# A change to a kernel

A Trainium2 kernel in raw Bass. Each change is traced through the code before it is run; then its result is given, and at the end why.

## The inputs

From the reference program:

~~~python
D_MODEL = 1024
BATCH = 1
SEQ = 512
DEPTH = 2
N_META = 16
BLOCK = 128
EPS = 1e-6
FOX_HEADS = 8
FOX_HEAD_DIM = 64
MLA_HEADS = 8
MLA_Q_RANK = 256
MLA_KV_RANK = 128
MLA_NOPE_DIM = 64
MLA_ROPE_DIM = 32
MLA_V_DIM = 64
ROPE_THETA = 10000.0
SWA_Q_HEADS = 8
SWA_KV_HEADS = 2
SWA_HEAD_DIM = 64
WINDOW = 128
N_BRANCH = 3
BRANCH_WIDTH = FOX_HEADS * FOX_HEAD_DIM
D_FF = 2816
CONV_WIDTH = 3
IN_SPLITS = (FOX_HEADS * FOX_HEAD_DIM, FOX_HEADS * FOX_HEAD_DIM, FOX_HEADS * FOX_HEAD_DIM, FOX_HEADS,
             MLA_Q_RANK, MLA_KV_RANK, MLA_ROPE_DIM,
             SWA_Q_HEADS * SWA_HEAD_DIM, SWA_KV_HEADS * SWA_HEAD_DIM, SWA_KV_HEADS * SWA_HEAD_DIM,
             N_BRANCH * D_MODEL)
IN_WIDTH = sum(IN_SPLITS)
kernel_name = 'hybrid_fox_mla_swa_convffn'
_drawn_inputs = setup_inputs
def setup_inputs(seed: int = 0) -> dict:
    key = jax.random.key(seed)
    ks = jax.random.split(key, 23)
    f32 = jnp.float32
    nrm = lambda k, shape, s: jax.random.normal(k, shape, f32) * s
    gain = lambda k, shape: 1.0 + 0.1 * jax.random.normal(k, shape, f32)
    return {
        'x': nrm(ks[0], (BATCH, SEQ, D_MODEL), 1.0),
        'meta_tokens': nrm(ks[1], (N_META, D_MODEL), 1.0),
        'norm1_g': gain(ks[2], (DEPTH, D_MODEL)),
        'w_in': nrm(ks[3], (DEPTH, D_MODEL, IN_WIDTH), D_MODEL ** -0.5),
        'fox_forget_b': 3.0 + 0.1 * jax.random.normal(ks[4], (DEPTH, FOX_HEADS), f32),
        'fox_q_g': gain(ks[5], (DEPTH, FOX_HEAD_DIM)),
        'fox_k_g': gain(ks[6], (DEPTH, FOX_HEAD_DIM)),
        'mla_q_a_g': gain(ks[7], (DEPTH, MLA_Q_RANK)),
        'mla_w_q_up': nrm(ks[8], (DEPTH, MLA_Q_RANK, MLA_HEADS * (MLA_NOPE_DIM + MLA_ROPE_DIM)), MLA_Q_RANK ** -0.5),
        'mla_kv_a_g': gain(ks[9], (DEPTH, MLA_KV_RANK)),
        'mla_w_kv_up': nrm(ks[10], (DEPTH, MLA_KV_RANK, MLA_HEADS * (MLA_NOPE_DIM + MLA_V_DIM)), MLA_KV_RANK ** -0.5),
        'mla_q_g': gain(ks[11], (DEPTH, MLA_NOPE_DIM + MLA_ROPE_DIM)),
        'mla_k_g': gain(ks[12], (DEPTH, MLA_NOPE_DIM + MLA_ROPE_DIM)),
        'swa_q_g': gain(ks[13], (DEPTH, SWA_HEAD_DIM)),
        'swa_k_g': gain(ks[14], (DEPTH, SWA_HEAD_DIM)),
        'swa_sinks': nrm(ks[15], (DEPTH, SWA_Q_HEADS), 0.5),
        'w_branch': nrm(ks[16], (DEPTH, N_BRANCH, BRANCH_WIDTH, D_MODEL), BRANCH_WIDTH ** -0.5),
        'w_o': nrm(ks[17], (DEPTH, D_MODEL, D_MODEL), D_MODEL ** -0.5),
        'norm2_g': gain(ks[18], (DEPTH, D_MODEL)),
        'ffn_w_up': nrm(ks[19], (DEPTH, D_MODEL, 2 * D_FF), D_MODEL ** -0.5),
        'ffn_conv_w': nrm(ks[20], (DEPTH, CONV_WIDTH, 2 * D_FF), CONV_WIDTH ** -0.5),
        'ffn_conv_b': nrm(ks[21], (DEPTH, 2 * D_FF), 0.02),
        'ffn_w_down': nrm(ks[22], (DEPTH, D_FF, D_MODEL), D_FF ** -0.5),
    }
def setup_inputs(seed=0):
    import zlib
    import numpy as np
    out = dict(_drawn_inputs(seed))
    spreads = {}
    factors = {'fox_forget_b': 31.056,
     'mla_q_a_g': 4.684,
     'mla_kv_a_g': 2.97,
     'mla_q_g': 4.521,
     'mla_k_g': 4.714,
     'swa_q_g': 2.956,
     'swa_k_g': 2.999,
     'swa_sinks': 26.602,
     'ffn_conv_b': 2.684,
     'fox_k_g': 3.095}
    for name, (base, spread) in spreads.items():
        noise = np.random.default_rng([zlib.crc32(name.encode()), seed]).standard_normal(out[name].shape)
        drawn = base * np.exp(spread * noise) if base else spread * noise
        out[name] = jnp.asarray(drawn.astype(out[name].dtype))
    for name, factor in factors.items():
        out[name] = (out[name] * factor).astype(out[name].dtype)
    return out
~~~

## The kernel

This version passes the check below. Parts that the changes do not touch are left out, as marked.

~~~python
import concourse.bass as bass
import numpy as np
from concourse import mybir
F32 = mybir.dt.float32
F32R = mybir.dt.float32r
ALU = mybir.AluOpType
ACT = mybir.ActivationFunctionType
P = 128
D = 1024
DEPTH = 2
SEQ = 512
META = 16
T = META + SEQ
TH = T // 2
TK = T + 2
KD = D // P
HEADS = 8
HD = 64
ROPE = 32
MQ = HD + ROPE
D_FF = 2816
FT = D_FF // P
EPS = 1e-6
NEG = -1.0e30
BIG = 3.0e38
PAIRS = HEADS // 2
KT = SEQ // P
MAX_PLACE = (None, 0, 2, 1)
FOX, MLA, SWA = range(3)
JOBS = [(FOX, p) for p in range(PAIRS)] + [(SWA, p) for p in range(PAIRS)] + [(MLA, p) for p in range(PAIRS)]
FIRST_JOB = {FOX: 0, SWA: PAIRS, MLA: 2 * PAIRS}
SWA_PAIRS = (0, 2, 1, 3)
SWA_HEADS = [2 * p + e for p in SWA_PAIRS for e in range(2)]
BLK = 8
CW = BLK * P
RAW, SPLIT = 2, 3
AHEAD = 2
OT_RING = 6
G_RING = 4
PT_RING = 3
ZERO_FIRST = [0, 2, 4, 6]
ZERO_STEP = 2
OFF = np.cumsum([0, 512, 512, 512, 8, 256, 128, 32, 512, 128, 128])
O_FQ, O_FK, O_FV, O_FF, O_CQ, O_CKV, O_KR, O_SQ, O_SK, O_SV, O_GATE = (int(v) for v in OFF)
PC_N1, PC_N2 = 0, 8
PC_FQ, PC_FK, PC_QA, PC_KVA, PC_MQ, PC_MK, PC_SQ, PC_SK, PC_MKN = 16, 17, 18, 20, 21, 22, 23, 24, 25
GAINS = 26
PC_FB = 26
PC_SINK = 27
PC_SB = 35
PC_CW = 43
PC_CB = PC_CW + 3 * 2 * FT
PC_ALL = PC_CB + 2 * FT
WIDE = 528
SWM = META + 2 * P
CC_ID = 0
CC_ONE = CC_ID + P
CC_PAIR = CC_ONE + P
CC_GF = CC_PAIR + P
CC_ZERO = CC_GF + GAINS
CC_FIRST = CC_ZERO + 1
CC_WIDE = CC_FIRST
CC_SWM = CC_WIDE + WIDE
CC_BAND = CC_SWM + SWM
CC_TRI = CC_BAND + 1
CC_T0 = CC_BAND + 2 * P
ENDS_K, ENDS_Q, TAIL = META + 1, META + 2, 32
CC_ENDS = CC_T0 + SEQ
CC_ALL = CC_ENDS + 2 * 2 * ENDS_Q
FILL_W = 66
CC_CS = CC_ALL
CC_STORED = CC_CS + T
MEAN_OF = {"fq": HD, "fk": HD, "sq": HD, "sk": HD, "cq": 2 * P, "ckv": P, "mq": MQ, "mk": MQ}
NORMED = ("fq", "fk", "sq", "sk", "cq", "ckv", "mq", "mk")
BLOCKS = {"ff": KD, "fq": KD, "fk": KD, "fv": KD, "cq": KD, "ckv": KD, "sq": KD, "sk": KD, "sv": KD,
          "mq": 2, "mk": 1, "mv": 1, "g": KD, "y": PAIRS}
G_STORED_IN_H = {4: 0, 5: 1, 6: 4, 7: 5}
Y_LAST = [4, 5, 6, 7, 0, 1, 2, 3]
STAT_LAG = 2
NORM_LAG = 4
RS_LEAD = 14
BEGIN = [66, 100, 127, 158, 194, 224, 255, 284, 325, 355, 388, 424]
ORDER = 'gF0 fk0 fv0 fq1 gF2 fk1 fq2 fk2 fv1 fv2 fq3 gF1 fk3 sq0 fv3 gF3 sk sq1 sq2 sv gF6 yF1 gF4 sq3 gF5 yF0 cq0 cq1 gF7 yF2 yF4 ckv yF5 yF6 mq1 yF3 mv0 mq0 yF7 gS0 mk0 gS1 mv1 mq2 gS3 gS2 mq3 yS1 mk1 gS5 mq4 yS0 mv2 gS4 mq5 yS2 mk2 gS6 mq6 yS3 gS7 yS4 mq7 yS5 mk3 gM0 gM5 mv3 yS6 yS7 gM6 gM1 gM4 gM2 gM7 gM3'
M_LEAD = 25
M_STEP = 2.0
NT_LEAD = 4
ST_HEAD = 7
PV_LAG = 3
ST_END = 10
ZEROS = 4
ZERO_AT = 17
FIRST_STAT = 1
FIRST_LEAD = 15
FIRST_STEP = 0.7
START = [9, 18, 10, 24, 14, 22, 15]
LAG = {('dve', 'M'): 1, ('act', 'O'): -1, ('pool', 'high'): 1, ('act', 'head copy'): 1, ('dve', 'rope'): 3, ('dve', 'join'): 3, ('act', 'high'): 1, ('act', 'layer stat'): 2, ('pe', 'RS'): -1, ('pool', 'extras2'): -4, ('pool', 'zero low'): -3, ('pe', 'PVM'): -1, ('pe', 'PV'): -1, ('act', 'VE'): -1, ('act', 'RS'): -2, ('pe', 'layer stat'): 3, ('dve', 'rope2'): 3, ('act', 'rope'): -2, ('sp', 'extras'): -3, ('dve', 'MM'): 0, ('dve', 'decay'): -3, ('pool', 'head copy'): 1, ('act', 'PVM'): -2, ('pe', 'M'): 1, ('act', 'decay'): 2, ('dve', 'decay2'): 1, ('act', 'STM'): -1, ('act', 'ST'): -1, ('pool', 'ones'): -3, ('dve', 'turn'): 2, ('pe', 'NT'): 1, ('dve', 'recip'): -2, ('dve', 'heads'): -1, ('pool', 'zero values'): 1, ('dve', 'layer stat'): -2, ('act', 'tanh'): 2, ('pool', 'extras'): -4, ('pe', 'MM'): 1}
NUDGE = {}
LATE = {'sk': 3, 'cq': 8, 'fv': 1, 'fq': 1, 'mq': 1, 'mv': 0, 'fk': 0, 'mk': 2, 'sv': 1, 'ckv': 3, 'sq': 1}
# ... lines 99 to 119 left out
    for window in range(2):
# ... lines 121 to 125 left out
    def factor(n, extra=1.0):
        return -extra / (2.0 * n)
# ... lines 128 to 136 left out
def position_rows():
    out = np.zeros((1 + HEADS, 2, TK), np.float32)
    out[0, 0] = 1.0
    out[0, 1, 0:T] = np.arange(T)
    for h, head in enumerate(SWA_HEADS):
        slope = 2.0 ** -(head + 1)
        out[1 + h, 0, 1:T + 1] = slope * np.arange(T)
        out[1 + h, 1, 1:T + 1] = -slope
    return out
class Signal:
    def __init__(self, nc, name, counts):
        self.sem = nc.alloc_semaphore(name)
        self.name, self.n = name, 0
        self.known = counts[name] if counts else None
        self.marks = {}
    def tick(self, key, by=1):
        self.n += by
        self.marks[key] = self.n
        return by
    def at(self, *key):
        return self.known[key] if self.known else 1
class Tile:
    def __init__(self, kind, m, i):
        self.kind, self.m, self.i = kind, m, i
        self.nk = BLOCKS[kind]
        self.slot = i % 2
        self.freed = None
        self.joint = None
        self.n = None
        self.raw = None
def label(step):
    return " ".join(f"{x.kind}{x.m}" if isinstance(x, Tile) else str(x) for x in step if not isinstance(x, dict))
def mixer_plan():
    tiles, order, start, end = [], [], {}, {}
    def tile(kind, m=0):
        t = Tile(kind, m, len(tiles))
        tiles.append(t)
        return t
    def run(*ts):
        for t in ts:
            for k in range(t.nk):
                order.append((t, k))
# ... lines 179 to 193 left out
        for before, after in zip(mine, mine[1:]):
# ... lines 195 to 197 left out
    def put(i, rank, *step):
        events.append((i, rank, len(events), step))
    def place(step):
        return step + ({"bank": None, "before": []},)
# ... lines 202 to 294 left out
    for engine in ("pe", "dve", "act", "pool", "sp"):
# ... lines 296 to 346 left out
PLAN = weight_plan(mixer_plan()["order"])
CHUNKS = DEPTH * len(PLAN) // BLK
assert len(PLAN) % BLK == 0
def build(nc, W, H, PRM, CST, POS, OUT, SCR, counts):
    plan = mixer_plan()
    tiles, order = plan["tiles"], plan["order"]
    LB = len(PLAN)
    at = [(nc.sbuf_base + 63) // 64 * 64]
    def sb(name, shape, dt=F32, offset=None):
        size = int(np.prod(shape[1:])) * 4
        if offset is None:
            offset = at[0]
            at[0] += (size + 31) // 32 * 32
        return nc.alloc_sbuf_tensor_at(name, shape, dt, offset=offset)
    xh = sb("xh", [P, KD, T], F32R)
    xl = sb("xl", [P, KD, T], F32R)
    raw = sb("raw", [P, RAW, CW])
# ... lines 364 to 390 left out
    gq = sb("gq", [P, T])
# ... lines 392 to 396 left out
    at[0] = act_at
# ... lines 398 to 400 left out
    at[0] = mixer_end
    rawt = sb("rawt", [P, 3, T])
# ... lines 403 to 430 left out
    ps = [nc.alloc_psum_tensor(f"ps{i}", [P, 1024], F32) for i in range(4)]
# ... lines 432 to 437 left out
    CENTRE = 512 - TH
    SLOTS = (2, 3, 0, 1)
    DN_SLOTS = (2, 3, 0, 1, 0, 1, 2, 3)
    def full(slot):
        return ps[slot][:, CENTRE:CENTRE + T]
    def last_bank(m):
        return ps[SLOTS[m // 2]][:, m % 2 * 512:m % 2 * 512 + SEQ]
    def half(slot, j):
        return ps[slot][:, CENTRE + j * TH:CENTRE + (j + 1) * TH]
    signals = []
    def S(name):
        s = Signal(nc, name, counts)
        signals.append(s)
        return s
    s_first = nc.alloc_semaphore("first_constants_loaded")
    s_cst = nc.alloc_semaphore("constants_loaded")
    s_cs = nc.alloc_semaphore("turns_loaded")
    s_prm = nc.alloc_semaphore("params_loaded")
    s_hin = [nc.alloc_semaphore(f"input_loaded{i}") for i in range(KD // 2)]
    s_out = nc.alloc_semaphore("output_stored")
    s_raw = [nc.alloc_semaphore(f"chunk_loaded{i}") for i in range(RAW)]
    s_hi = nc.alloc_semaphore("chunk_high_part")
    s_lo = nc.alloc_semaphore("chunk_split")
    s_start = nc.alloc_semaphore("chunk_started")
    ready_made = S("small_tiles_ready")
    tile_ready = S("tile_ready")
    residual_updated = S("residual_updated")
    residual_squared = S("residual_squared")
    sum_ready = S("sum_squares_ready")
    high_ready = S("high_part_ready")
    low_ready = S("low_part_ready")
    copied = S("tile_copied")
    squared = S("tile_squared")
    squares_joined = S("latent_squares_joined")
    stat_ready = S("statistic_ready")
    guess_ready = S("rsqrt_guess_ready")
    stat_copied = S("statistic_copied")
    layer_scale = S("layer_scale_ready")
    values_scaled = S("values_scaled")
    raw_taken = S("tile_scaled_down")
    query_turned = S("query_turned")
    rope_copied = S("rope_key_copied")
    rope_scaled = S("rope_key_scaled")
    key_filled = S("key_filled")
    gate_taken = S("gate_copied")
    values_tail = S("values_tail_transposed")
    values_ended = S("values_tail_placed")
    stat_taken = S("statistic_taken")
    normed = S("tile_normed")
    logit_taken = S("decay_logit_taken")
    decay_logit = S("decay_logit")
    decay_log1p = S("decay_log1p")
    decay_ready = S("decay_rows_ready")
    rope_squared = S("rope_key_squared")
    rope_stat = S("rope_key_statistic_ready")
    rope_summed = S("rope_key_sum_copied")
# ... lines 494 to 565 left out
    def value_set(br, p):
        return value_sets.index({FOX: f"fv{p}", SWA: f"sv{p % 2}", MLA: f"mv{p}"}[br])
    def last_job(v):
        return max(j for j, (br, p) in enumerate(JOBS) if value_set(br, p) == v)
    def ot_at(j):
        return j % OT_RING
# ... lines 572 to 590 left out
    def two_groups(row, by, n):
        return bass.AP(row.tensor, row.offset, [row.ap[0], [by, 2], [1, n]])
    def rows_of(br, e):
        if br == MLA:
            return slice(0, MQ), slice(0, MQ + 1)
        if e == 0:
            return slice(0, HD + 2), slice(0, MQ + 1)
        return slice(0, P), slice(0, P)
    def head_rows(br, e):
        return slice(0, MQ) if br == MLA else slice(e * HD, (e + 1) * HD)
    def key_tile(br, t):
        if br == SWA:
            q0 = META if t == 0 else P * t - 2
            return P * t, P, q0, min(T - q0, SEQ if t == 0 else 2 * P)
        q0 = max(META, P * t)
        return 1 + P * t, P, q0, T - q0
    ST_ITEMS = [(e, t) for e in range(2) for t in range(KT)]
    def pt_slot(j, e, t):
        return (j * 2 * KT + e * KT + t) % PT_RING
    def pt_before(j, e, t):
        i = j * 2 * KT + e * KT + t - PT_RING
        return None if i < 0 else (i // (2 * KT), *ST_ITEMS[i % (2 * KT)])
# ... lines 613 to 625 left out
    def gate_tile(m):
        br, d = m
        if br == FOX:
            return merged[:, d, :]
        if br == MLA and d in G_STORED_IN_H:
            return h[:, G_STORED_IN_H[d], :]
        i = d if br == SWA else KD + d
        return gsb[:, i % G_RING, :]
    def gate_before(m):
        br, d = m
        if br == FOX or (br == MLA and d in G_STORED_IN_H):
            return None
        i = (d if br == SWA else KD + d) - G_RING
        return (SWA, i) if 0 <= i < KD else None
    def rows_filled(l, i):
        s, key = (zeroed, (0, 0)) if l == 0 and i == 0 else (filled[i], (l,))
        return s.sem, s.at(*key)
    block = nc.Block()
    with block as blk:
        @blk.sync
        def _(sp):
            def load(n):
                if n >= CHUNKS:
                    return
                if n >= RAW:
                    sp.wait_ge(s_lo, n - RAW + 1)
                sp.dma_start(raw[:, n % RAW, :], W[n, :, :]).then_inc(s_raw[n % RAW], 16)
            def advance(l, i):
                n = l * LB + i
                if n % BLK == 0:
                    load(n // BLK + AHEAD + RAW)
# ... lines 657 to 666 left out
            for l in range(DEPTH):
# ... lines 668 to 704 left out
                last = len(JOBS) - 1
                sp.wait_ge(scores_ready.sem, scores_ready.at(l, last, 1, KT - 1))
                if l > 0:
                    sp.wait_ge(spilled.sem, spilled.at(l - 1))
# ... lines 709 to 726 left out
        def _(pool):
            began = {"last": None}
            def settled():
                if began["last"]:
                    sem, n = began["last"]
                    pool.wait_ge(sem, n)
            def chunk_low(c):
                if c >= CHUNKS:
                    return
                pool.wait_ge(s_hi, c + 1)
                settled()
                for a in range(0, CW, CW // 4):
                    part = slice(a, a + CW // 4)
                    ins = nc.gpsimd.tensor_tensor(wl[c % SPLIT][:, part], raw[:, c % RAW, part],
                                                  wh[c % SPLIT][:, part].bitcast(F32), ALU.subtract)
                ins.then_inc(s_lo, 1)
                began["last"] = (s_lo, c + 1)
            def advance(l, i):
                n = l * LB + i
                if n % BLK == 0:
                    chunk_low(n // BLK + AHEAD)
            def fill(t, lo, hi, i, e, c0, c1, value, by=1):
                settled()
                dst = t[lo:hi, i, e, c0:c1:by]
                ins = nc.gpsimd.tensor_copy(dst, unit[lo:hi, value:value + 1].broadcast_to([hi - lo, (c1 - c0 + by - 1) // by]))
                ins.then_inc(pool_step.sem, pool_step.tick(("fill", pool_step.n)))
                began["last"] = (pool_step.sem, pool_step.n)
# ... lines 754 to 757 left out
            def zero(i, n):
                t, lo, hi, e, c0, c1, value, by = fills[n]
                fill(t, lo, hi, i, e, c0, c1, value, by)
            nc.gpsimd.memset(unit[:, 0:1], 0.0)
            nc.gpsimd.memset(unit[:, 1:2], 1.0).then_inc(pool_step.sem, pool_step.tick(("unit",)))
            began["last"] = (pool_step.sem, pool_step.n)
# ... lines 764 to 769 left out
            for l in range(DEPTH):
                n_blocks = 0
                for s in plan["pool"]:
# ... lines 773 to 775 left out
                    elif s[0] == "first zero":
                        if l == 0 and s[1] == 0:
                            for lo, hi, n, value in ((0, P, 0, 0), (HD, HD + 2, 0, 1), (32, 34, 1, 1), (MQ, MQ + 1, 2, 1), (0, 1, 3, 1)):
# ... lines 779 to 781 left out
                                if value == 0:
                                    dst = dst.rearrange("p a b -> p (a b)")
                                nc.gpsimd.tensor_copy(dst, src).then_inc(patterned.sem, patterned.tick((value, n)))
                                began["last"] = (patterned.sem, patterned.at(value, n))
                    elif s[0] == "zero values":
# ... lines 787 to 791 left out
                        began["last"] = (pool_step.sem, pool_step.n)
# ... lines 793 to 797 left out
                            began["last"] = (pool_step.sem, pool_step.n)
                            settled()
                        nc.gpsimd.memset(vt[:, 0:1], 0.0).then_inc(pool_step.sem, pool_step.tick((l, "values")))
                        began["last"] = (pool_step.sem, pool_step.n)
# ... lines 802 to 813 left out
                    elif s[0] == "extras":
                        j = s[1]
                        if j >= 2:
                            pool.wait_ge(scores_ready.sem, scores_ready.at(l, j - 2, 1, KT - 1))
                            fill(xq, 0, 1, j % 2, 1, 0, T, 0)
                            settled()
# ... lines 820 to 835 left out
                            began["last"] = (pool_step.sem, pool_step.n)
# ... lines 837 to 840 left out
                                began["last"] = (pool_step.sem, pool_step.n)
                        settled()
                        pool.sem_inc(extras_placed.sem, extras_placed.tick((l, j)))
                    elif s[0] == "ones":
                        j = s[1]
                        pool.wait_ge(scores_ready.sem, scores_ready.at(l, j - 2, 1, KT - 1))
                        fill(xk, MQ, MQ + 1, j % 2, 1, 0, TK, 1)
                        settled()
# ... lines 849 to 861 left out
                                began["last"] = (query_low.sem, query_low.n)
# ... lines 863 to 872 left out
                                began["last"] = (key_low.sem, key_low.n)
# ... lines 874 to 878 left out
                            began["last"] = (key_low.sem, key_low.n)
# ... lines 880 to 886 left out
                                began["last"] = (latent_ready.sem, latent_ready.n)
# ... lines 888 to 893 left out
                            began["last"] = (latent_ready.sem, latent_ready.n)
# ... lines 895 to 901 left out
                            began["last"] = (query_low.sem, query_low.n)
# ... lines 903 to 911 left out
                                began["last"] = (key_low.sem, key_low.n)
# ... lines 913 to 918 left out
                        began["last"] = (heads_low.sem, heads_low.n)
# ... lines 920 to 922 left out
        def _(act):
            def copy(out, in_):
                return nc.scalar.activation(out, in_, ACT.Copy)
            table = {"now": None}
            def logarithms():
                if table["now"] != "ln":
                    nc.scalar.preload_act_table_set("natural_log_exp_and_others")
                    table["now"] = "ln"
            def follows(ins):
                ins.then_inc(act_step.sem, act_step.tick(("a", act_step.n)))
                act.wait_ge(act_step.sem, act_step.n)
            def guess_root(n, bias):
                follows(nc.scalar.activation(square[:, :], ssum[:, :], ACT.Ln, scale=1.0 / n, bias=bias))
                follows(nc.scalar.activation(rstd[:, :], square[:, :], ACT.Exp, scale=-0.5))
                return nc.scalar.activation(square[:, :], rstd[:, :], ACT.Square)
            def rsqrt_guess(key, slot, n):
                act.wait_ge(stat_ready.sem, stat_ready.at(*key))
                copy(ssum[:, :], full(slot)).then_inc(stat_copied.sem, stat_copied.tick(key))
                act.wait_ge(stat_copied.sem, stat_copied.at(*key))
                return guess_root(n, epsb[:, 0:1])
            act.dma_start(prm[:, :, :], PRM[:, :, :]).then_inc(s_prm, 16)
            logarithms()
            def high_input(l, k):
                nc.scalar.activation(xh[:, k, :], h[:, k, :], ACT.Identity,
                                     scale=prm[:, l, PC_N1 + k:PC_N1 + k + 1]).then_inc(
                    high_ready.sem, high_ready.tick((l, "n1", k)))
# ... lines 949 to 955 left out
            for l in range(DEPTH):
                for s in plan["act"]:
# ... lines 958 to 963 left out
                    elif s[0] == "done":
                        t = s[1]
                        if t.kind in NORMED:
# ... lines 967 to 969 left out
                            if t.kind == "mq":
                                nc.scalar.activation(sq[0:MQ, t.n % 2, :], full(t.slot)[0:MQ, :],
                                                     ACT.Square).then_inc(squared.sem, squared.tick((l, t.i)))
                            else:
                                for before in raw_before[t.i]:
                                    act.wait_ge(raw_taken.sem, raw_taken.at(l, before))
                                copy(rawt[:, t.raw, :], full(t.slot)).then_inc(copied.sem, copied.tick((l, t.i)))
                                nc.scalar.activation(sq[:, t.n % 2, :], full(t.slot),
                                                     ACT.Square).then_inc(squared.sem, squared.tick((l, t.i)))
                        elif t.kind == "ff":
                            act.wait_ge(tile_ready.sem, tile_ready.at(l, t.i))
# ... lines 981 to 1033 left out
                    elif s[0] == "high":
# ... lines 1035 to 1038 left out
                        if j is not None:
                            if j >= 2:
                                act.wait_ge(scores_ready.sem, scores_ready.at(l, j - 2, 1, KT - 1))
                            else:
                                act.wait_ge(*rows_filled(l, j))
                            if l > 0 and j < 2:
                                act.wait_ge(spilled.sem, spilled.at(l - 1))
                        if t.kind in ("fq", "sq", "fk"):
                            act.wait_ge(raw_taken.sem, raw_taken.at(l, t.i))
                            dst, high, a = (xk, key_high, 1) if t.kind == "fk" else (xq, query_high, 0)
                            for e in range(2):
                                own = slice(e * HD, (e + 1) * HD)
                                copy(dst[own, j % 2, e, a:a + T], here[own, :]).then_inc(high.sem, high.tick((l, j, e)))
                            for e in range(2):
                                own, other = slice(e * HD, (e + 1) * HD), slice((1 - e) * HD, (2 - e) * HD)
# ... lines 1054 to 1081 left out
                    elif s[0] == "kfill":
                        j, e = s[1], s[2]
                        i, kv = j % 2, JOBS[j][1] % 2
                        src = slice(kv * HD, (kv + 1) * HD)
                        act.wait_ge(scores_ready.sem, scores_ready.at(l, j - 2, 1, KT - 1))
                        act.wait_ge(key_low.sem, key_low.at(l, "sk"))
                        own, other = slice(e * HD, (e + 1) * HD), slice((1 - e) * HD, (2 - e) * HD)
                        copy(xk[own, i, e, 1:T + 1], skh[src, :].bitcast(F32))
                        copy(yk[own, i, e, 1:T + 1], skh[src, :].bitcast(F32))
                        copy(yk[other, i, e, 1:T + 1], skl[src, :].bitcast(F32)).then_inc(
                            key_filled.sem, key_filled.tick((l, j)))
                    elif s[0] == "head copy":
# ... lines 1094 to 1106 left out
                        copy(rope_sum[:, j * TH:(j + 1) * TH], banks[place["bank"]][:, 0:TH]).then_inc(
                            rope_summed.sem, rope_summed.tick((l, j)))
                    elif s[0] in ("VT", "VE"):
                        t, second, place = s[1], s[2], s[3]
                        n = value_sets.index(f"{t.kind}{t.m}") + second
                        last = s[0] == "VE"
                        ready = values_tail if last else values_transposed
                        act.wait_ge(ready.sem, ready.at(l, n))
                        act.wait_ge(zeroed.sem, zeroed.at(l, "values"))
                        if n >= 2:
                            j = last_job(n - 2)
                            act.wait_ge(product_done.sem, product_done.at(l, j, 1, KT - 1))
                        window = t.kind == "sv"
                        dst = vx[:, n % 2, :, :].rearrange("p t (c f) -> p t c f", f=HD)
                        src = banks[place["bank"]].rearrange("p (t c f) -> p t c f", c=2, f=HD)
                        for e in range(2):
                            c = second if window else e
                            if last:
                                ins = copy(dst[TAIL:TAIL + ENDS_K, KT, 2 * e, :], src[0:ENDS_K, 0, c, :])
                            else:
                                copy(dst[0:ENDS_K, KT, 2 * e, :], src[0:ENDS_K, 0, c, :])
                                ins = copy(dst[:, 0:KT, 2 * e, :], src[:, 0:KT, c, :])
                        if last:
                            ins.then_inc(values_ended.sem, values_ended.tick((l, t.kind, t.m, second)))
                        else:
                            ins.then_inc(values_placed.sem, values_placed.tick((l, t.kind, t.m, second)))
                    elif s[0] == "NT":
                        j, place = s[1], s[2]
                        br, p = JOBS[j]
                        bank = banks[place["bank"]]
                        act.wait_ge(shift_transposed.sem, shift_transposed.at(l, j))
                        for e in range(2):
                            row = 0 if br != MLA and e == 1 else MQ
                            copy(xq[row:row + 1, j % 2, e, META:META + 3 * P], bank[32 * e:32 * e + 1, 0:3 * P])
                            copy(xq[row:row + 1, j % 2, e, META + 3 * P:T],
                                 bank[HD + 32 * e:HD + 32 * e + 1, P:2 * P])
                            ins = copy(xq[row:row + 1, j % 2, e, 0:META], bank[HD + 32 * e:HD + 32 * e + 1, 0:META])
                        ins.then_inc(shift_placed.sem, shift_placed.tick((l, j)))
                    elif s[0] == "STM":
# ... lines 1146 to 1150 left out
                        bank = banks[s[2]["bank"]]
                        src = bank[0:ENDS_K, 0:2 * HD].rearrange("p (e c) -> p e c", c=HD)
                        if br == SWA:
                            for e in range(2):
                                c = PC_SB + 2 * p + e
                                nc.scalar.activation(ptm[0:ENDS_K, e, 0:ENDS_Q], src[:, e, 0:ENDS_Q], ACT.Exp,
                                                     bias=prm[0:ENDS_K, l, c:c + 1])
                        else:
# ... lines 1159 to 1191 left out
                    elif s[0] == "O":
                        j, e = s[1], s[2]
                        act.wait_ge(product_done.sem, product_done.at(l, j, e, KT - 1))
                        own, other = slice(e * HD, (e + 1) * HD), slice((1 - e) * HD, (2 - e) * HD)
                        act.wait_ge(meta_heads_copied.sem, meta_heads_copied.at(l, j))
# ... lines 1197 to 1202 left out
                def square_residual(which, k):
                    act.wait_ge(residual_updated.sem, residual_updated.at(l, which, k))
                    if k >= 2:
                        act.wait_ge(sum_ready.sem, sum_ready.at(l, which, k - 2))
                    nc.scalar.activation(hsq[:, k % 2, :], h[:, k, :], ACT.Square).then_inc(
                        residual_squared.sem, residual_squared.tick((l, which, k)))
# ... lines 1209 to 1242 left out
        def _(pe):
            def weights(n):
                c = n // BLK
                if n % BLK == 0:
                    pe.wait_ge(s_lo, c + 1)
                a = n % BLK * P
                return wh[c % SPLIT][:, a:a + P], wl[c % SPLIT][:, a:a + P]
            def gemm(n, slot, x_hi, x_lo, first, last, skip=0):
                a_hi, a_lo = weights(n)
                parts = [(half(slot, 0)[:, skip:TH], slice(skip, TH)), (half(slot, 1), slice(TH, T))]
                for j, (out, sl) in enumerate(parts):
                    a = nc.tensor.matmul(out, a_hi, x_hi[:, sl], start=first, stop=False)
                    if n % BLK == 0 and j == 0:
                        a.then_inc(s_start, 1)
                    nc.tensor.matmul(out, a_hi, x_lo[:, sl], start=False, stop=False)
                for out, sl in parts:
                    ins = nc.tensor.matmul(out, a_lo, x_hi[:, sl], start=False, stop=last)
                return ins
            def gemm_in_bank(n, out, x_hi, x_lo, first, last):
                a_hi, a_lo = weights(n)
                a = nc.tensor.matmul(out, a_hi, x_hi, start=first, stop=False)
                if n % BLK == 0:
                    a.then_inc(s_start, 1)
                nc.tensor.matmul(out, a_hi, x_lo, start=False, stop=False)
                return nc.tensor.matmul(out, a_lo, x_hi, start=False, stop=last)
            def stat(slot, rhs, lhs, first=True, last=True):
                for j in range(2):
                    ins = nc.tensor.matmul(half(slot, j), lhs, rhs[:, j * TH:(j + 1) * TH], start=first, stop=last)
                return ins
            def bank_free(l, place):
                for name, key in place["before"]:
                    pe.wait_ge(by_name[name].sem, by_name[name].at(l, *key))
            for l in range(DEPTH):
# ... lines 1276 to 1279 left out
                for s in plan["pe"]:
# ... lines 1281 to 1315 left out
                    elif s[0] == "stat":
                        t = s[1]
                        pe.wait_ge(squared.sem, squared.at(l, t.i))
                        if t.kind == "mq":
                            pe.wait_ge(query_turned.sem, query_turned.at(l, t.i))
                        if t.kind == "cq":
                            pe.wait_ge(squares_joined.sem, squares_joined.at(l))
# ... lines 1323 to 1339 left out
                        nc.tensor.matmul(banks[place["bank"]][:, 0:TH], ones[ROPE:HD, :],
                                         krr[ROPE:HD, j * TH:(j + 1) * TH], start=True, stop=True).then_inc(
                            rope_stat.sem, rope_stat.tick((l, j)))
                    elif s[0] in ("VT", "VE"):
# ... lines 1344 to 1356 left out
                        else:
                            a = c0 + SEQ
                            nc.tensor.transpose(bank[0:ENDS_K, 0:P], vt[:, a:a + ENDS_K], ident).then_inc(
                                values_tail.sem, values_tail.tick((l, n)))
                    elif s[0] in ("M", "MM"):
# ... lines 1362 to 1443 left out
                    elif s[0] == "PVM":
# ... lines 1445 to 1448 left out
                        if kind == "sv" and m == 1:
                            m, second = 0, 1
                        pe.wait_ge(values_placed.sem, values_placed.at(l, kind, m, second))
                        pe.wait_ge(values_ended.sem, values_ended.at(l, kind, m, second))
                        pe.wait_ge(meta_probs_ready.sem, meta_probs_ready.at(l, j))
                        bank_free(l, place)
# ... lines 1455 to 1460 left out
                    elif s[0] == "PV":
# ... lines 1462 to 1466 left out
                        if t == 0:
                            kind, m, second = value_sets[v][0:2], int(value_sets[v][2]), 0
                            if kind == "sv" and m == 1:
                                m, second = 0, 1
                            pe.wait_ge(values_placed.sem, values_placed.at(l, kind, m, second))
                            pe.wait_ge(values_ended.sem, values_ended.at(l, kind, m, second))
                            if e == 1:
                                pe.wait_ge(heads_copied.sem, heads_copied.at(l, j, 0))
# ... lines 1475 to 1481 left out
                pe.wait_ge(shift_placed.sem, shift_placed.at(l, len(JOBS) - 1))
                pe.wait_ge(probs_ready.sem, probs_ready.at(l, len(JOBS) - 1, 1, KT - 1))
                pe.wait_ge(heads_copied.sem, heads_copied.at(l, len(JOBS) - 1, 1))
                pe.wait_ge(meta_heads_copied.sem, meta_heads_copied.at(l, len(JOBS) - 1))
# ... lines 1486 to 1550 left out
        def _(dve):
            def high_part(c):
                if c >= CHUNKS:
                    return
                dve.wait_ge(s_raw[c % RAW], 16 * (c // RAW + 1))
                if c >= SPLIT:
                    dve.wait_ge(s_start, c - SPLIT + 2)
                nc.vector.tensor_copy(wh[c % SPLIT][:, :], raw[:, c % RAW, :]).then_inc(s_hi, 1)
            def advance(l, i):
                n = l * LB + i
                if n % BLK == 0 and n > 0:
                    high_part(n // BLK + AHEAD)
            def step(ins, *key):
                ins.then_inc(dve_step.sem, dve_step.tick(key))
                dve.wait_ge(dve_step.sem, dve_step.at(*key))
            def newton(l, name, n, has_eps=False, out=rstd):
                dve.wait_ge(guess_ready.sem, guess_ready.at(l, name))
                if has_eps:
                    ins = nc.vector.tensor_tensor(square[:, :], ssum[:, :], square[:, :], ALU.mult)
                else:
                    ins = nc.vector.scalar_tensor_tensor(out=square[:, :], in0=ssum[:, :], scalar=n * EPS,
                                                         in1=square[:, :], op0=ALU.add, op1=ALU.mult)
                step(ins, l, "newton", name)
                nc.vector.scalar_tensor_tensor(out=out[:, :], in0=square[:, :], scalar=-3.0 * n, in1=rstd[:, :],
                                               op0=ALU.add, op1=ALU.mult).then_inc(
                    normed.sem, normed.tick((l, name)))
                dve.wait_ge(normed.sem, normed.at(l, name))
            def low_input(l, k):
                dve.wait_ge(high_ready.sem, high_ready.at(l, "n1", k))
                nc.vector.scalar_tensor_tensor(out=xl[:, k, :], in0=h[:, k, :], scalar=prm[:, l, PC_N1 + k:PC_N1 + k + 1],
                                               in1=xh[:, k, :].bitcast(F32), op0=ALU.mult, op1=ALU.subtract).then_inc(
                    low_ready.sem, low_ready.tick((l, "n1", k)))
            def low_of_merged(l, d):
                dve.wait_ge(merged_high.sem, merged_high.at(l, d))
                nc.vector.tensor_tensor(ml[:, d, :], merged[:, d, :], mh[:, d, :].bitcast(F32),
                                        ALU.subtract).then_inc(merged_low.sem, merged_low.tick((l, d)))
            def sum_square(l, which, k):
                dve.wait_ge(residual_squared.sem, residual_squared.at(l, which, k))
                squares = merged[:, k, :] if l < 0 else hsq[:, k % 2, :]
                if k == 0:
                    nc.vector.tensor_copy(hsum[:, :], squares).then_inc(
                        sum_ready.sem, sum_ready.tick((l, which, k)))
                else:
                    dve.wait_ge(sum_ready.sem, sum_ready.at(l, which, k - 1))
                    nc.vector.tensor_tensor(hsum[:, :], hsum[:, :], squares, ALU.add).then_inc(
                        sum_ready.sem, sum_ready.tick((l, which, k)))
# ... lines 1597 to 1618 left out
            for k in range(KD):
                low_input(0, k)
                if k == 0:
                    high_part(0)
                    dve.wait_ge(s_hi, 1)
                    nc.vector.tensor_tensor(wl[0][:, :], raw[:, 0, :], wh[0][:, :].bitcast(F32), ALU.subtract).then_inc(
                        s_lo, 1)
                elif k == 3:
# ... lines 1627 to 1639 left out
            for l in range(DEPTH):
                n_blocks = 0
                for s in plan["dve"]:
# ... lines 1643 to 1652 left out
                    elif s[0] == "join":
                        t = s[1]
                        dve.wait_ge(squared.sem, squared.at(l, t.i))
                        nc.vector.tensor_tensor(sq[:, t.n % 2, :], sq[:, 0, :], sq[:, 1, :], ALU.add).then_inc(
                            squares_joined.sem, squares_joined.tick((l,)))
# ... lines 1658 to 1672 left out
                    elif s[0] == "done":
                        t = s[1]
                        src = full(t.slot)
                        if t.kind in ("fv", "sv"):
                            n = value_sets.index(f"{t.kind}{t.m}")
# ... lines 1678 to 1680 left out
                            nc.vector.scalar_tensor_tensor(
                                out=vt[:, 1:T + 1], in0=src, scalar=-0.5 / D, in1=lrstd[:, :],
                                op0=ALU.mult, op1=ALU.mult).then_inc(
                                values_scaled.sem, values_scaled.tick((l, t.kind, t.m)))
                        elif t.kind == "g":
                            dve.wait_ge(tile_ready.sem, tile_ready.at(l, t.i))
                            if t.m[0] == MLA and t.m[1] in G_STORED_IN_H:
                                dve.wait_ge(scores_ready.sem, scores_ready.at(l, len(JOBS) - 2, 1, KT - 1))
                            elif t.m[0] != FOX:
                                before = gate_before(t.m)
                                if before is None:
                                    dve.wait_ge(key_filled.sem, key_filled.at(l, FIRST_JOB[SWA] + 1))
                                else:
                                    dve.wait_ge(gate_used.sem, gate_used.at(l, "sum", *before))
                            nc.vector.scalar_tensor_tensor(
                                out=gate_tile(t.m), in0=src, scalar=-0.5 / D, in1=lrstd[:, :],
                                op0=ALU.mult, op1=ALU.mult).then_inc(gate_taken.sem, gate_taken.tick((l,) + t.m))
                        elif t.kind == "mq":
                            dve.wait_ge(tile_ready.sem, tile_ready.at(l, t.i))
                            main, turned = rawt[:, t.raw, :], rawt[:, (t.raw + 1) % 3, :]
                            for before in raw_before[t.i]:
                                dve.wait_ge(raw_taken.sem, raw_taken.at(l, before))
                            nc.vector.tensor_tensor(turned[HD:MQ, :], src[MQ:P, :], gq[MQ:P, :], ALU.mult)
                            dve.wait_ge(squared.sem, squared.at(l, t.i))
                            nc.vector.tensor_tensor(main[0:MQ, :], src[0:MQ, :], gq[0:MQ, :], ALU.mult).then_inc(
                                query_turned.sem, query_turned.tick((l, t.i)))
                        elif t.kind == "y":
                            br, d = t.m
                            gate = gate_tile(t.m)
                            dve.wait_ge(tile_ready.sem, tile_ready.at(l, t.i))
                            dve.wait_ge(gate_ready.sem, gate_ready.at(l, br, d))
                            nc.vector.scalar_tensor_tensor(out=gate, in0=gate, scalar=1.0, in1=src, op0=ALU.add,
                                                           op1=ALU.mult).then_inc(
                                gate_used.sem, gate_used.tick((l, br, d)))
                            dve.wait_ge(gate_used.sem, gate_used.at(l, br, d))
                            if br != FOX:
                                nc.vector.tensor_tensor(merged[:, d, :], merged[:, d, :], gate, ALU.add).then_inc(
                                    gate_used.sem, gate_used.tick((l, "sum", br, d)))
                                dve.wait_ge(gate_used.sem, gate_used.at(l, "sum", br, d))
                            if br == MLA and d != Y_LAST[0]:
# ... lines 1721 to 1732 left out
                            dve.wait_ge(s_cst, 32)
                        dve.wait_ge(s_cs, 16 * (l + 1))
                        fm, fl = osum[32:32 + HEADS, 0:T], oraw[32:32 + HEADS, 0:T]
                        fs, nld = oraw[0:HEADS, 0:T], osum[0:HEADS, 0:T]
                        dve.wait_ge(decay_log1p.sem, decay_log1p.at(l))
                        step(nc.vector.tensor_tensor(fs, fl, fm, ALU.subtract), l, "decay", 0)
                        step(nc.vector.tensor_tensor_scan(nld, cs[0:HEADS, :], fs, 0.0, ALU.mult, ALU.add),
                             l, "decay", 1)
                        step(nc.vector.tensor_copy(nd[0:HEADS, 0, :], nld), l, "decay", 3)
                        nc.vector.tensor_tensor(nd[0:HEADS, 1, :], nld, nd[0:HEADS, 0, :].bitcast(F32),
                                                ALU.subtract).then_inc(decay_ready.sem, decay_ready.tick((l,)))
                    elif s[0] == "turn":
                        t = s[1]
                        main, turned = rawt[:, t.raw, :], rawt[:, (t.raw + 1) % 3, :]
                        dve.wait_ge(query_turned.sem, query_turned.at(l, t.i))
                        nc.vector.tensor_tensor(main[HD:MQ, :], main[HD:MQ, :], turned[HD:MQ, :], ALU.add).then_inc(
                            dve_step.sem, dve_step.tick((l, "turned", t.m)))
                    elif s[0] == "newton":
                        t = s[1]
                        newton(l, t.i, MEAN_OF[t.kind], has_eps=t.kind not in ("mq", "mk"))
                        low_parts_taken(l, t)
                    elif s[0] == "norm":
                        t, part = s[1], s[2]
                        here = q32[:, t.n % 2, :]
                        src = rawt[:, t.raw, :]
                        done = t.i
                        if t.kind in ("fq", "sq", "fk", "sk"):
                            col = {"fq": PC_FQ, "sq": PC_SQ, "fk": PC_FK, "sk": PC_SK}[t.kind]
                            ins = nc.vector.scalar_tensor_tensor(out=here, in0=src, scalar=gain[:, l, col:col + 1],
                                                                 in1=rstd[:, :], op0=ALU.mult, op1=ALU.mult)
                        elif t.kind == "cq":
                            done = t.joint.i if part == 0 else t.i
                            a = t.joint.raw if part == 0 else t.raw
                            ins = nc.vector.scalar_tensor_tensor(
                                out=q32[:, part, :], in0=rawt[:, a, :],
                                scalar=gain[:, l, PC_QA + part:PC_QA + part + 1],
                                in1=rstd[:, :], op0=ALU.mult, op1=ALU.mult)
                        elif t.kind == "ckv":
                            ins = nc.vector.scalar_tensor_tensor(
                                out=q32[:, 0, :], in0=src, scalar=gain[:, l, PC_KVA:PC_KVA + 1],
                                in1=rstd[:, :], op0=ALU.mult, op1=ALU.mult)
                        elif t.kind == "mq":
                            dve.wait_ge(dve_step.sem, dve_step.at(l, "turned", t.m))
                            ins = nc.vector.tensor_tensor(here[0:MQ, :], src[0:MQ, :], rstd[0:MQ, :], ALU.mult)
                        else:
# ... lines 1778 to 1802 left out
                    elif s[0] in ("M", "MM"):
# ... lines 1804 to 1818 left out
                        else:
# ... lines 1820 to 1832 left out
                            elif part == "4b":
                                dve.wait_ge(max_taken.sem, max_taken.at(l, j, e, "4a"))
                                start = nma[:, e, :]
                            nc.vector.tensor_tensor_reduce(sc, sc, mask, -1.0, start, ALU.add, ALU.min, dst).then_inc(
                                max_taken.sem, max_taken.tick((l, j, e, part)))
                    elif s[0] == "STM":
# ... lines 1839 to 1879 left out
                def residual(which, k, slot, scalar):
                    dve.wait_ge(tile_ready.sem, tile_ready.at(l, which, k))
                    nc.vector.scalar_tensor_tensor(out=h[:, k, :], in0=full(slot), scalar=scalar, in1=h[:, k, :],
                                                   op0=ALU.mult, op1=ALU.add).then_inc(
                        residual_updated.sem, residual_updated.tick((l, which, k)))
                def advance_by(n):
                    for _ in range(n):
                        advance(l, count["n"])
                        count["n"] += 1
# ... lines 1889 to 1901 left out
                for f in range(FT):
                    for side, dst in ((0, cg), (1, cv)):
# ... lines 1904 to 1911 left out
                        dve.wait_ge(tile_ready.sem, tile_ready.at(l, "up", t))
                        nc.vector.tensor_tensor(src[:, skip:T], src[:, skip:T], rstd[:, skip:T], ALU.mult).then_inc(
                            up_scaled.sem, up_scaled.tick((l, t)))
                        dve.wait_ge(conv_scaled.sem, conv_scaled.at(l, t))
# ... lines 1916 to 1918 left out
                        nc.vector.scalar_tensor_tensor(
                            out=dst[:, skip + 2:T], in0=src[:, skip:T - 2], scalar=prm[:, l, cw:cw + 1],
                            in1=dst[:, skip + 2:T], op0=ALU.mult, op1=ALU.add).then_inc(
                            up_freed.sem, up_freed.tick((l, t)))
                    dve.wait_ge(up_freed.sem, up_freed.at(l, 2 * f + 1))
# ... lines 1924 to 1942 left out
def pack_weights(inp):
# ... lines 1944 to 1948 left out
        at = {"fq": O_FQ, "fk": O_FK, "fv": O_FV, "cq": O_CQ, "ckv": O_CKV, "sq": O_SQ, "sk": O_SK, "sv": O_SV}
# ... lines 1950 to 1986 left out
    W = np.zeros((CHUNKS, P, CW), np.float32)
# ... lines 1988 to 1995 left out
    def cols(x, n):
        return x.reshape(n, P).T
# ... lines 1998 to 2019 left out
def kernel(**inputs):
# ... lines 2021 to 2031 left out
    def program(counts):
        nc = bacc.Bacc("TRN2", target_bir_lowering=False, num_devices=1, dynamic_dma_scratch_size=2048)
        args = [nc.dram_tensor(n, a.shape, F32, kind="ExternalInput").ap() for n, a in arrays.items()]
        args.append(nc.dram_tensor("out", (P, KD, SEQ), F32, kind="ExternalOutput").ap())
        args.append(nc.dram_tensor("residual", (P, KD, T), F32, kind="Internal").ap())
        return nc, build(nc, *args, counts)
# ... lines 2038 to 2044 left out
~~~

## The check

Each version is built for the chip and then run in the instruction-level simulator with its race detector on. The run must end, and the outputs must be finite and agree with the reference within bounds. A version can fail by a data race, a semaphore race, a deadlock, NaN or inf, wrong values, a read of memory that it has not written, or a refusal by the build. The simulator fills memory that was never written with NaN and refuses most reads of bytes that still belong to an earlier tile.

## Change 1, to the kernel above

~~~diff
--- before.py
+++ after.py
@@ -475,7 +475,8 @@
     layer_scale = S("layer_scale_ready")
     values_scaled = S("values_scaled")
     raw_taken = S("tile_scaled_down")
-    query_turned = S("query_turned")
+    query_turned = S("query_multiplied")
+    rows_shifted = S("query_turned_rows_shifted")
     rope_copied = S("rope_key_copied")
     rope_scaled = S("rope_key_scaled")
     key_filled = S("key_filled")
@@ -1119,13 +1120,13 @@
                         window = t.kind == "sv"
                         dst = vx[:, n % 2, :, :].rearrange("p t (c f) -> p t c f", f=HD)
                         src = banks[place["bank"]].rearrange("p (t c f) -> p t c f", c=2, f=HD)
-                        for e in range(2):
-                            c = second if window else e
-                            if last:
-                                ins = copy(dst[TAIL:TAIL + ENDS_K, KT, 2 * e, :], src[0:ENDS_K, 0, c, :])
-                            else:
-                                copy(dst[0:ENDS_K, KT, 2 * e, :], src[0:ENDS_K, 0, c, :])
-                                ins = copy(dst[:, 0:KT, 2 * e, :], src[:, 0:KT, c, :])
+                        if window:
+                            src = src[:, :, second:second + 1, :].broadcast_to([P, src.shape[1], 2, HD])
+                        if last:
+                            ins = copy(dst[TAIL:TAIL + ENDS_K, KT, 0:3:2, :], src[0:ENDS_K, 0, :, :])
+                        else:
+                            copy(dst[0:ENDS_K, KT, 0:3:2, :], src[0:ENDS_K, 0, :, :])
+                            ins = copy(dst[:, 0:KT, 0:3:2, :], src[:, 0:KT, :, :])
                         if last:
                             ins.then_inc(values_ended.sem, values_ended.tick((l, t.kind, t.m, second)))
                         else:
@@ -1697,12 +1698,9 @@
                                 op0=ALU.mult, op1=ALU.mult).then_inc(gate_taken.sem, gate_taken.tick((l,) + t.m))
                         elif t.kind == "mq":
                             dve.wait_ge(tile_ready.sem, tile_ready.at(l, t.i))
-                            main, turned = rawt[:, t.raw, :], rawt[:, (t.raw + 1) % 3, :]
                             for before in raw_before[t.i]:
                                 dve.wait_ge(raw_taken.sem, raw_taken.at(l, before))
-                            nc.vector.tensor_tensor(turned[HD:MQ, :], src[MQ:P, :], gq[MQ:P, :], ALU.mult)
-                            dve.wait_ge(squared.sem, squared.at(l, t.i))
-                            nc.vector.tensor_tensor(main[0:MQ, :], src[0:MQ, :], gq[0:MQ, :], ALU.mult).then_inc(
+                            nc.vector.tensor_tensor(rawt[:, t.raw, :], src, gq[:, :], ALU.mult).then_inc(
                                 query_turned.sem, query_turned.tick((l, t.i)))
                         elif t.kind == "y":
                             br, d = t.m
@@ -1745,6 +1743,9 @@
                         t = s[1]
                         main, turned = rawt[:, t.raw, :], rawt[:, (t.raw + 1) % 3, :]
                         dve.wait_ge(query_turned.sem, query_turned.at(l, t.i))
+                        nc.vector.tensor_copy(turned[HD:MQ, :], main[MQ:P, :]).then_inc(
+                            rows_shifted.sem, rows_shifted.tick((l, t.i)))
+                        dve.wait_ge(rows_shifted.sem, rows_shifted.at(l, t.i))
                         nc.vector.tensor_tensor(main[HD:MQ, :], main[HD:MQ, :], turned[HD:MQ, :], ALU.add).then_inc(
                             dve_step.sem, dve_step.tick((l, "turned", t.m)))
                     elif s[0] == "newton":
~~~

### Trace

1. The hunks, in order.
 - Signals: `query_turned` keeps its Python name but is created as `"query_multiplied"`. A new Signal, `rows_shifted`, is added.
 - ACT `VT`/`VE`: the loop over `e` becomes strided copies into `vx` with `0:3:2`. For `sv`, the PSUM source is broadcast over its `c` dimension.
 - DVE `done` of `mq`: two multiplies with `wait_ge(squared...)` between them become one 128-row multiply from `full(t.slot)` and `gq` into `rawt[:, t.raw, :]`. The `squared` wait is gone.
 - DVE `turn`: a `tensor_copy` of rows 96..127 of `main` to rows 64..95 of `turned`, with an increment of and a wait on `rows_shifted`, goes before the add.

2. Signals. `S(name)` allocates one semaphore and looks up `counts[name]`. Does the rename leave a user of the old string? Printed uses go through the variable: `query_turned.tick((l, t.i))`, the PE stat wait and the turn wait. `bank_free` looks names up through `by_name[name]`, and the lines that fill `place["before"]` are left out. The printed places given a small bank are RS, VT, NT, STM and the like, while an `mq` tile uses a full slot. No printed line names the old string, so nothing follows from the rename. `rows_shifted` is ticked and waited on with the same key, `(l, t.i)`. Each tick adds 1 and each increment adds 1, so every wait can be met: mq0 to mq7 in layer 0 give 1..8 and layer 1 gives 9..16.

3. ACT value copies, shapes. `src = banks[...].rearrange("p (t c f) -> p t c f", c=2, f=HD)`. A 512-column bank gives [128, 4, 2, 64].
 - Window case with second = 0: `src[:, :, 0:1, :]` is [128, 4, 1, 64], broadcast to [128, 4, 2, 64] with a step of 0 on c.
 - Destination `dst[:, 0:KT, 0:3:2, :]` takes c = 0 and 2, the same indices as `2 * e` for e = 0, 1. Its shape is [128, 4, 2, 64].
 - For `fv` and `mv`, c of the source equals e, as before.
 - For second = 1, both destinations take source c = 1, as before.

4. ACT value copies, legality and bytes. Is the operand shape allowed? It has a partition dimension and three free dimensions, which fits the 4-D tensor layout. A zero step on a source only repeats a read. Each inner run is 64 fp32 values, and the PSUM read starts on a 4-byte element. The tail copy reads `src[0:ENDS_K, 0, :, :]`, that is 17 partitions by 128 columns. The PE wrote exactly `bank[0:ENDS_K, 0:P]`, so no unwritten column is read. The destination starts at partition TAIL = 32 and keeps c = 0, 2. The waits on `ready`, `zeroed` and `product_done` remain ahead of these copies. The increment stays on the last copy, issued after the other one on ACT's in-order queue, as in the old loop. This hunk moves the same values.

5. DVE `turn`, data. `main[MQ:P, :]` is rows 96..127 of `rawt[:, t.raw, :]`, written by the new full-height multiply. The wait on `query_turned.at(l, t.i)` stands before the copy, so it reads finished bytes. The Trainium skill's VectorE page says that DRAIN does not make a same-engine read after a write safe. Here the add reading `turned` follows `dve.wait_ge(rows_shifted.sem, ...)`, a completion wait. The two SBUF inputs of the add both start at partition 64, the same quadrant. Values: rows 96..127 times `gq[MQ:P]`, moved to 64..95, equal the former direct product. `gq` was already read on rows 0..95 and 96..127, so every row has a user in the passing form.

6. Could `turned` be overwritten or still in use when the copy runs later? The write has moved from `done` to `turn`. The waits for `raw_before[t.i]` were taken at `done`, before the multiply, and cover the earlier tenants. A later tenant of slot (t.raw + 1) % 3 would wait for `raw_taken`, if its `raw_before` lists this tile; that list is not printed. The old code kept `turned` live until the same add, so the last read that a later tenant must respect has not moved. For example, with t.raw = 1 the scratch is slot 2, rows 64..95, in both versions. No printed line shows a new overlap.

7. Does the PE overwrite the PSUM slot too early? The stat step has `pe.wait_ge(squared.sem, squared.at(l, t.i))` and, for `mq`, `pe.wait_ge(query_turned.sem, ...)`. It waits for both readers separately, so the statistic's matmul into that slot follows both even though `query_turned` no longer implies `squared`. That closes the write-after-read question at the stat.

8. Then what did the removed `dve.wait_ge(squared.sem, squared.at(l, t.i))` order? ACT at `done` of `mq` runs `nc.scalar.activation(sq[0:MQ, t.n % 2, :], full(t.slot)[0:MQ, :], ACT.Square)` and increments `squared`. It reads PSUM partitions 0..95, quadrants 0, 1 and 2.
 - Before: DVE first read `src[MQ:P, :]`, partitions 96..127, quadrant 3 alone, which cannot meet ACT's quadrants. It then waited on `squared` and only after that read `src[0:MQ, :]`.
 - After: DVE waits on `tile_ready.at(l, t.i)` and the `raw_before` entries, then reads `src`, all four quadrants.

9. Banks by number. CENTRE = 512 - 264 = 248, so `full(slot)` is columns 248..775 of a 1024-column tensor: 264 columns in each of the slot's two banks. For an `mq` tile in slot 0 these are both banks of `ps[0]`. ACT walks the same columns on partitions 0..95 as DVE does. Both are 528-element streams from the same two banks, lasting several hundred ns each.

10. Is there another order between the two reads? ACT to DVE: `squared` was the edge, and the new branch has no wait on it. DVE to ACT: a wait by ACT's square on `query_turned` of the same tile would have closed a cycle in the passing kernel, where `query_turned` came after `squared`. So the unprinted lines 967 to 969 cannot hold one. `raw_before` concerns earlier tiles. `stat_ready` of this tile comes after both. The first case is mq1 of layer 0, the first `mq` in `ORDER`, and all 16 `mq` tiles share the pattern. `LAG` and the plan create no cross-engine edge between these two reads.

11. Do two reads matter? The Trainium skill's PSUM page says that two different engines on one bank and quadrant at once raise `PSUM_COLLISION`, reads against reads included, and that colliding readers mostly get wrong data. Different quadrants of one bank are clean. That is exactly the distinction the old split respected. Since the PE stat waits separately for both signals and the two readers write different tensors (`sq` and `rawt`), the removed wait had no other visible purpose than keeping ACT and DVE off the same quadrants.

12. Weighing. The `vx` copies, the shifted rows and the new semaphore hold. No deadlock arises, since the change removes one cross-engine wait and adds only a same-engine wait after its producer. The values would be right if the reads did not collide. The remaining fault is the unordered ACT and DVE access to quadrants 0..2 of both banks of every `mq` slot, met first at mq1 of layer 0. The one doubt is how strictly the detector treats two reads. The forecast is a PSUM bank conflict reported as a data race.

Verdict before the run: it fails with a data race (chance of passing: 22 in 100).

### Result

The version failed with a data race.

~~~text
PsumBankConflict: PSUM bank conflict (core 0): Activation READ(ps0) and the earlier DVE READ(ps0) both use PSUM bank 0, partitions 0-31, and nothing orders them: the earlier instruction is DVE instruction #426 and engine Activation is only synchronized with DVE instructions through #425.
Prior Instruction I-22882 : DVE TensorTensor wait:S[tile_scaled_down]>=15 out=[dt.float32@rawt_82_set+528:[[1584, 128], [1, 528]]] in=[dt.float32@ps0_set+248:[[1024, 128], [1, 528]], dt.float32@gq_76_set:[[528, 128], [1, 528]]] op=AluOpType.mult  update:S[query_multiplied]++1
Current Instruction I-3777 : ACT Activation wait:S[statistic_ready]>=15 out=[dt.float32@sq_83_set:[[1056, 96], [1, 528]]] in=[dt.float32@ps0_set+248:[[1024, 96], [1, 528]], 0, 1, 0] func=ActivationFunctionType.Square  update:S[tile_squared]++1
~~~

## Trying a fix

Step 8 found this fault. DVE's 128-row multiply, instruction #426, and ACT's 96-row Square both read ps0 from column 248; ACT is ordered only through #425. Bank 0, partitions 0-31, is one shared quadrant. The full-height multiply must wait for tile_squared.

~~~diff
--- before.py
+++ after.py
@@ -1701,4 +1701,5 @@
                             for before in raw_before[t.i]:
                                 dve.wait_ge(raw_taken.sem, raw_taken.at(l, before))
+                            dve.wait_ge(squared.sem, squared.at(l, t.i))
                             nc.vector.tensor_tensor(rawt[:, t.raw, :], src, gq[:, :], ALU.mult).then_inc(
                                 query_turned.sem, query_turned.tick((l, t.i)))
~~~

The wait puts every DVE read of an mq slot after ACT's Square has completed, in all four quadrants and both banks. The passing kernel held DVE at the same count in the same step, so no new cycle is expected, and no semaphore count changes. The remaining risk is a fault hidden behind the conflict, most likely in the scratch rows that turn now writes later, or in the strided vx copies. Chance of passing: 90 in 100.

The patched version passed the check.

The pass confirms that the wait on `squared` orders the two reads of the slot and that no further fault appears in the checked run; the patched version was not run on a chip. The patch cures the fault and keeps all of the change's hunks. It gives up one overlap: DVE's read of partitions 96 to 127, which once could run beside ACT's `Square`, now waits too. No hunk was tested alone.

## Why change 1 failed

The rule is in the message, and the Trainium skill's PSUM page agrees: two engines on one bank and quadrant collide, reads against reads included. Before the change, the early DVE read stayed in quadrant 3, and the wait on `squared` stood before the read of `src[0:MQ, :]`.

A run on a chip could go wrong too: the page says that colliding reads mostly return wrong data. Whether this pair overlaps in time on a chip was not tested.

The trace in hindsight. The forecast was right. Steps 8 to 10 decided it, and step 11 supplied the rule for two reads.

The result settles the doubt in step 12 about how strictly two reads are treated: the checker reports them. The message does not name the tile, so "mq1 of layer 0" stays likely. Step 2 (entries of `before`), step 6 (`raw_before`) and step 10 (ACT's left-out waits) rested partly on unprinted lines; the message confirms step 10's missing order. The patched version keeps the strided `vx` copies of steps 3 and 4 and the shifted-row copy of step 5, and its pass agrees with those steps.

To carry over. When split PSUM reads are merged into one taller read and a wait between them disappears, list the bank and 32-partition quadrants of every other engine's access, reads included, and find the semaphore that orders each overlapping pair.
